# A change to a kernel

A Trainium2 kernel in raw Bass. Each change is traced through the code before it is run; then its result is given, and at the end why.

## The inputs

From the reference program:

~~~python
D_MODEL = 1024
BATCH = 1
SEQ = 1024
DEPTH = 1
DEC_BATCH = 8
DEC_SEQ = 4
PAST_LEN = 8192
PAGE_SIZE = 128
HEAD_DIM = 64
D_A = D_MODEL // 2
N_HEADS_A = D_A // HEAD_DIM
DILATED_PATTERNS = ((128, 1), (512, 4), (2048, 16))
MAX_WINDOW = max(w for w, _ in DILATED_PATTERNS)
BAND_BLOCK = 128
POOL_WINDOWS = (2, 4, 8, 16)
N_POOL_GROUPS = len(POOL_WINDOWS)
D_B = D_MODEL // 4
POOL_GROUP_DIM = D_B // N_POOL_GROUPS
POOL_BUF = max(POOL_WINDOWS) - 1
D_C = D_MODEL // 4
N_HEADS_C = D_C // HEAD_DIM
N_MEM = 256
D_MIX = D_A + D_B + D_C
D_IN = 3 * D_A + D_B + D_C
SPLITS = (D_A, 2 * D_A, 3 * D_A, 3 * D_A + D_B)
N_EXPERT_GROUPS = 4
EXPERTS_PER_GROUP = 8
TOP_K_INNER = 2
D_EXPERT = D_MODEL // 4
DN_ALPHA = (2.0 * DEPTH) ** 0.25
DN_BETA = (8.0 * DEPTH) ** -0.25
LN_EPS = 1e-5
ATTN_SCALE = HEAD_DIM ** -0.5
kernel_name = "hymba_dilated_pool_hmoe_step"
~~~

The reference program's inputs, by name, type and shape:

~~~text
x_prompt: float32 [1, 1024, 1024]
x_sample: float32 [8, 4, 1024]
cache_win_k: float32 [1, 8, 2048, 8, 64]
cache_win_v: float32 [1, 8, 2048, 8, 64]
state_pool: float32 [1, 8, 15, 256]
cache_mem_k: float32 [1, 8, 256, 4, 64]
cache_mem_v: float32 [1, 8, 256, 4, 64]
mem_prompt: float32 [1, 256, 1024]
w_in: float32 [1, 1024, 2048]
w_mem_kv: float32 [1, 1024, 512]
w_pool: float32 [1, 4, 64, 64]
pool_scale: float32 [1, 256]
w_o: float32 [1, 1024, 1024]
ln1_g: float32 [1, 1024]
ln1_b: float32 [1, 1024]
ln2_g: float32 [1, 1024]
ln2_b: float32 [1, 1024]
w_r1: float32 [1, 1024, 4]
b_r1: float32 [1, 4]
w_r2: float32 [1, 4, 1024, 8]
b_r2: float32 [1, 4, 8]
w_gate: float32 [1, 4, 8, 1024, 256]
w_up: float32 [1, 4, 8, 1024, 256]
w_down: float32 [1, 4, 8, 256, 1024]
~~~

## The kernel

This version passes the check below. Parts that the changes do not touch are left out, as marked.

~~~python
from contextlib import ExitStack
import concourse.bass as bass
# ... lines 3 to 8 stand in the diff
AX = mybir.AxisListType
P = 128
D = 1024
KT = D // P
SEQ = 1024
DB, DT = 8, 4
SMP = DB * DT
TOK = SEQ + SMP
CH = SEQ // P + 1
HD = 64
HA, HC = 8, 4
D_A, D_B, D_C = 512, 256, 256
N_MEM = 256
WB = 2048
PB = 15
PATTERNS = ((128, 1), (512, 4), (2048, 16))
NG, EPG = 4, 8
NE = NG * EPG
DE = 256
ALPHA = 2.0 ** 0.25
EPS = 1e-5
QS = -(HD ** -0.5)
MASKED = 1e30
FAR = [16 * j + t for j in range((WB - 512) // 16) for t in range(DT)]
NEAR = list(range(WB - 512, WB))
ROWS = FAR + NEAR
# ... lines 35 to 40 stand in the diff
BLOCKS = NPAIR // CAP
def distance_bias(dist):
# ... lines 43 to 77 left out
        self.eng, self.sem, self.n = eng, sem, 0
# ... lines 79 to 82 left out
def build(nc, I, O):
    ctx = ExitStack()
# ... lines 85 to 91 stand in the diff
        h1_d = nc.dram_tensor("h1_d", [TOK, D], F32, kind="Internal").ap()
        pair_d = nc.dram_tensor("pair_d", [NPAIR, D], F32, kind="Internal").ap()
        def at(off, *dims):
            n = int(np.prod(dims))
            v = AR[:, off:off + n]
            if len(dims) == 2:
                v = v.rearrange("p (a b) -> p a b", a=dims[0])
            elif len(dims) == 3:
                v = v.rearrange("p (a b c) -> p a b c", a=dims[0], b=dims[1])
            elif len(dims) == 4:
                v = v.rearrange("p (a b c d) -> p a b c d", a=dims[0], b=dims[1], c=dims[2])
            return v
        def bank(n):
            return PS[:, 512 * n:512 * n + 512]
        ident, tri, ones, iota = (CS[:, P * n:P * n + P] for n in range(4))
        pool_inv = CS[:, 4 * P:4 * P + 34].rearrange("p (a b) -> p a b", a=2)
        tok1 = CS[:, 4 * P + 34:4 * P + 34 + CH]
        valid = CS[:, 4 * P + 34 + CH:4 * P + 34 + 2 * CH]
        QT, KTT, QC, UH = at(0, 4, TOK), at(4224, 4, TOK), at(8448, 2, TOK), 16
        V = at(10560, CH, D_A)
        KM, VM = at(15168, 2, N_MEM), at(15680, 2, D_C)
        UP = at(16192, 2, UH + SEQ)
        US = at(16192 + 2 * (UH + SEQ), 2, DB, PB + DT)
        USF = at(16192 + 2 * (UH + SEQ), 2 * DB, PB + DT)
        SS = at(16192, 2, 960)
# ... lines 117 to 125 stand in the diff
        PTS = at(18576 + 6 * TOK, 2, 8, P)
# ... lines 127 to 130 left out
        SBIAS = at(49808, 960)
        DG = [at(50768 + 2 * P * s, 2, P) for s in range(2)]
        KN = at(51280, 512)
# ... lines 134 to 148 stand in the diff
        XG = [at(30864 + D * s, D) for s in range(2)]
        XGT = [at(32912 + D * s, KT, P) for s in range(2)]
# ... lines 151 to 157 stand in the diff
        BN = ST[:, 300:300 + 24].rearrange("p (c s) -> p c s", c=2)
# ... lines 159 to 166 left out
        EB = at(35365, BLOCKS).bitcast(U32)
# ... lines 168 to 183 stand in the diff
        s_rd, s_dg, s_inv = sem("s_rd"), sem("s_dg"), sem("s_inv")
# ... lines 185 to 191 stand in the diff
        s_h1d = sem("s_h1d")
# ... lines 193 to 201 left out
        s_gb2, s_ah = sem("s_gb2"), sem("s_ah")
        s_yp = [sem(f"s_yp{i}") for i in range(3)]
        s_fp, s_zero = sem("s_fp"), sem("s_zero")
        s_f, s_f1, s_fz, s_fo, s_std2, s_nr2 = (sem(n) for n in ("s_f", "s_f1", "s_fz", "s_fo", "s_std2", "s_nr2"))
# ... lines 206 to 214 left out
            return eng.If(eng.value_load(FLAG[0:1, 0:1], min_val=0, max_val=1) > 0)
# ... lines 216 to 253 stand in the diff
        unit_items = []
        for u, (kind, hp, i) in enumerate(units):
# ... lines 256 to 258 left out
        NI = len(items)
        def item_done(eng, n):
            if n % 2 == 0:
                eng.wait_ge(s_Td, n // 2 + 1)
            else:
                eng.wait_ge(s_Ta, n // 2 + 1)
        extra = {u: [] for u in range(-1, NU)}
        extra[-1] = [("knew",)]
        sample_steps = ([("pool", j) for j in range(5)] + [("ss", s) for s in range(6)] + [("st", 0, 0), ("st", 0, 1)]
                        + [("ss", 6), ("ss", 7), ("pv", 0, 0), ("pv", 0, 1), ("st", 1, 0), ("st", 1, 1)]
# ... lines 269 to 277 stand in the diff
        x_before = [sum(len(extra[w]) for w in range(-1, u)) for u in range(NU)]
        ring_user = [e for e in xlist if e[0] in ("ss", "pv", "ms", "mpv")]
        ring_no = {e: n for n, e in enumerate(ring_user)}
# ... lines 281 to 289 left out
        def load_table(sp, hp):
# ... lines 291 to 297 stand in the diff
            off = RING[n % 2]
            if e[0] == "ss":
                return [at(off, 4, 4 * KC)], [I["winkT"][e[1]].rearrange("p a n -> p a n")]
            if e[0] == "pv":
                dst = at(off, 2, 4, 512)
                to, srcs = [], []
# ... lines 304 to 317 left out
        def load_gu(sp, e, j):
            for w, d in (("w_gate", WG), ("w_up", WU)):
                src = I[w][bass.ds(e, 1)].rearrange("o (k p) n -> p (o k) n", p=P)
                sp.dma_start(d[j], src).then_inc(s_g[j], 16)
        def load_dn(sp, e, j):
            src = I["w_down"][bass.ds(e, 1)].rearrange("o (k p) n -> p (o k) n", p=P)
            sp.dma_start(WD[j], src).then_inc(s_wd[j], 16)
        def load_expert(sp, e, j):
            load_gu(sp, e, j)
            load_dn(sp, e, j)
        R0 = 13600 + 324
        RM, RMP = at(R0, CH, NE), at(R0 + 288, CH, NE)
        RE = [at(R0 + 576, CH, NE), at(R0 + 864, CH, NE)]
        RL = at(R0 + 1152, CH, NE)
        RANK = at(17800, CH, NE)
        RX = at(R0 + 1440, CH, NE)
        RV = AR[:, 9216:9216 + 2 * CH * 96].rearrange("p (k c n) -> p k c n", k=2, c=CH)
        OH = [at(32912 + P * s, P) for s in range(4)]
        IDX = at(34960, 3 * NE).bitcast(U32)
        IDF = at(35056, 3 * NE)
        def transposed_out(eng, copy, n):
# ... lines 339 to 347 left out
        GS = IDF[:, 2 * NE:3 * NE]
        @block.sync
        def _(sp):
# ... lines 351 to 386 stand in the diff
                    load_table(sp, 3)
# ... lines 388 to 392 left out
                if n == 1:
                    proj_done(sp, NPROJ - 1)
                    sp.dma_start(O["kT"].rearrange("(m p) n -> p m n", p=P), KTT[:, :, 0:SEQ]).then_inc(s_store, 16)
                    sp.dma_start(O["v"].rearrange("(c p) n -> p c n", p=P), V[:, 0:CH - 1, :]).then_inc(s_store, 16)
                    sp.dma_start(O["kmT"].rearrange("(m p) n -> p m n", p=P), KM).then_inc(s_store, 16)
                    sp.dma_start(O["vm"].rearrange("(m p) n -> p m n", p=P), VM).then_inc(s_store, 16)
                    sp.dma_start(O["uT"].rearrange("(m p) n -> p m n", p=P), UP[:, :, UH + SEQ - PB:UH + SEQ]).then_inc(s_store, 16)
                    sp.wait_ge(s_state, 48)
                    sp.dma_start(O["poolT_s"], USF[:, :, DT:DT + PB]).then_inc(s_store, 16)
                    for b in range(DB):
                        sp.dma_start(O["win_v_s"][b, WB - DT:WB, :], V[DT * b:DT * b + DT, CH - 1, :]).then_inc(s_store, 16)
                    sp.wait_ge(s_xe, xnum[("knew",)] + 1)
                    for b in range(DB):
# ... lines 406 to 413 stand in the diff
            sp.wait_ge(s_store, 16 * (6 + 2 * DB))
            for v, n in (("ln1_g", 0), ("ln1_b", 1)):
                sp.dma_start(GB[:, n, :], I[v].unsqueeze(0).broadcast_to([P, D])).then_inc(s_gb, 16)
            sp.dma_start(WRT, I["w_r"].rearrange("(k p) e -> p k e", p=P)).then_inc(s_gb, 16)
            sp.dma_start(RT[:, 0:36], I["b_r"].unsqueeze(0).broadcast_to([P, 36])).then_inc(s_gb, 16)
            def store_h1(c):
                sp.wait_ge(s_h1, c + 1)
                sp.dma_start(h1_d[c * P:c * P + rows(c), :], H1[0:rows(c), c, :]).then_inc(s_h1d, 16)
            for c in range(CH):
# ... lines 423 to 438 stand in the diff
                    sp.wait_ge(s_gu, i * 4 + (j - 3))
# ... lines 440 to 442 left out
            with overflow(sp):
                sp.wait_ge(s_y, NE)
                sp.wait_ge(o_eb, 1)
                with sp.Fori(0, BLOCKS) as b:
                    e = sp.value_load(EB[0:1, bass.ds(b, 1)], min_val=0, max_val=NE - 1)
                    sp.wait_ge(o_free, b + 1)
                    for w, d in (("w_gate", WG), ("w_up", WU), ("w_down", WD)):
                        sp.dma_start(d[0], I[w][bass.ds(e, 1)].rearrange("o (k p) n -> p (o k) n", p=P)).then_inc(o_w, 16)
                sp.wait_ge(o_s, 16 * BLOCKS)
# ... lines 452 to 458 stand in the diff
            def store_y(c):
                sp.wait_ge(s_fo, c + 1)
                sp.wait_ge(s_fp, c + 1)
                sp.dma_start(O["y"][c * P:c * P + rows(c), :], RF[c % 3][0:rows(c), :]).then_inc(s_out[c % 3], 16)
            for c in range(CH):
# ... lines 464 to 467 left out
                sp.dma_start(YP[c % 3][0:rows(c), :, :], pr[c * P:c * P + rows(c), :, :]).then_inc(s_yp[c % 3], 16)
# ... lines 469 to 474 left out
            for i in range(2):
                sp.wait_ge(s_copy[i], 16 * DB * 2)
        @block.tensor
# ... lines 478 to 499 stand in the diff
            def scores(u):
# ... lines 501 to 503 left out
                if kind == "c" and units[u - 2][0] == "c":
                    pe.wait_ge(s_exp, 2 * (u - 1))
# ... lines 506 to 516 left out
            def transposes(n):
                u, blocks, _ = items[n]
# ... lines 519 to 547 left out
            def x_step(e, u):
# ... lines 549 to 582 left out
                elif e[0] == "st":
                    _, g, hf = e
# ... lines 585 to 589 left out
                elif e[0] == "pv":
                    _, g, p = e
# ... lines 592 to 627 left out
            for u in range(NU):
# ... lines 629 to 633 left out
                        values(n - 1)
# ... lines 635 to 653 stand in the diff
                m = rows(c)
# ... lines 655 to 661 left out
            def router(c):
                m = rows(c)
                if c == 0:
                    pe.wait_ge(s_gb, 64)
# ... lines 666 to 732 left out
            with overflow(pe):
                pe.wait_ge(s_yd, NE)
                pe.wait_ge(s_ya, NE)
                with pe.Fori(0, BLOCKS) as b:
# ... lines 737 to 753 left out
                    for n in range(2):
                        for f in range(2):
                            last = mm(bank(4 + n), AT[0][:, f, :], WD[0][:, f, 512 * n:512 * n + 512], f == 0, f == 1)
                    last.then_inc(o_y, 1)
            with pe.Else():
# ... lines 759 to 771 stand in the diff
                    transposed_out(act, nc.scalar.copy, n).then_inc(s_Ta, 1)
            def exps(u, s):
# ... lines 774 to 780 left out
                src = sp[:, 0:w] if kind == "w" else PS[:, score_at(u, s):score_at(u, s) + w]
                nc.scalar.activation(sp[:, 0:w], src, ACT.Exp, scale=-1.0, bias=MN[:, x:x + 1],
                                     accum_out=DEN[:, x:x + 1]).then_inc(s_exp, 1)
# ... lines 784 to 800 left out
            for u in range(NU):
# ... lines 802 to 806 left out
                for j, n in enumerate(mine):
# ... lines 808 to 810 left out
                    for s in range(2):
                        if not small and j == min(2 * s, len(mine) - 1):
# ... lines 813 to 819 stand in the diff
                    act.wait_ge(s_ht, 2 * c + hf + 1)
                    if c >= 2:
                        act.wait_ge(s_rt, c - 1)
                    nc.scalar.copy(H1T[c % 2][:, 4 * hf:4 * hf + 4, 0:m],
                                   bank(4 + hf).rearrange("p (j n) -> p j n", j=4)[:, :, 0:m]).then_inc(s_hte, 1)
            for c in range(CH):
                m = rows(c)
# ... lines 827 to 836 stand in the diff
            act.wait_ge(s_rx, 1)
# ... lines 838 to 854 left out
            def y_half(i, j, first):
# ... lines 856 to 859 left out
                nc.scalar.activation(YS[j % 2][:, 0:512], PS[:, 2048 + 1024 * (j % 2):2048 + 1024 * (j % 2) + 512], ACT.Copy,
                                     scale=GS[:, bass.ds(e, 1)]).then_inc(s_ya, 1)
# ... lines 862 to 875 left out
            with overflow(act):
                with act.Fori(0, BLOCKS) as b:
# ... lines 878 to 883 left out
                    nc.scalar.activation(YS[0][:, 0:512], bank(4), ACT.Copy, scale=OLF[:, 2:3]).then_inc(o_ya, 1)
# ... lines 885 to 894 left out
        def _(dve):
            step = Steps(dve, s_dve)
# ... lines 897 to 910 stand in the diff
                    for hp in range(4):
                        for s in range(2):
                            r = slice(64 * s, 64 * s + 64)
                            last = V_.tensor_copy(QBD[r, g, hp, :, (2 * hp + s) * DT:(2 * hp + s) * DT + DT],
                                                  QT[r, hp, SEQ + 16 * g:SEQ + 16 * g + 16].rearrange("p (b t) -> p b t", t=DT))
                for hp in range(2):
                    for s in range(2):
                        for o in range(2):
                            r = slice(64 * s, 64 * s + 64)
                            c = o * 16 + (2 * hp + s) * DT
                            last = V_.tensor_copy(QBM[r, hp, :, c:c + DT].rearrange("p (b o) t -> p b o t", o=2)[:, :, o, :],
                                                  QC[r, hp, SEQ:TOK].rearrange("p (b o t) -> p b o t", o=2, t=DT)[:, :, o, :])
                last.then_inc(s_srd, 1)
# ... lines 924 to 942 left out
            def inverse(u):
                dve.wait_ge(s_exp, 2 * u + 2)
                V_.reciprocal(RD[:, 2 * u:2 * u + 2], DEN[:, 2 * u:2 * u + 2]).then_inc(s_rd, 1)
            def o_out(u):
# ... lines 947 to 951 left out
                V_.tensor_tensor(CAT[:, hp + (0 if kind == "w" else 6), i * P:i * P + P], b[:, 0:P], INV,
                                 ALU.mult).then_inc(s_OB, 1)
            def affine2(c):
                r = RF[c % 3][0:rows(c), 0:LN_SPLIT]
# ... lines 956 to 963 stand in the diff
                V_.tensor_scalar(p[:, 0:w], p[:, 0:w], SRD[:, g:g + 1], None, ALU.mult).then_inc(s_srd, 1)
            def x_out(e):
# ... lines 966 to 968 left out
                if e[0] == "knew":
                    V_.tensor_copy(KN[0:SMP, :], bx[0:SMP, :]).then_inc(s_xe, 1)
                elif e[0] == "pool":
                    if e[1] < 4:
                        t, hf = e[1] // 2, e[1] % 2
                        V_.tensor_scalar(CAT[:, 4 + t, 512 * hf:512 * hf + 512], bx, PSC[:, t:t + 1], None, ALU.mult).then_inc(s_xe, 1)
# ... lines 975 to 991 left out
                elif e[0] == "st":
                    _, g, hf = e
# ... lines 994 to 1033 left out
            for u in range(NU):
# ... lines 1035 to 1038 left out
                for j, n in enumerate(mine):
# ... lines 1040 to 1042 left out
                    for s in range(2):
                        if u + 2 < NU and j == min(2 * s, len(mine) - 1):
# ... lines 1045 to 1055 stand in the diff
                if c == 0:
                    dve.wait_ge(s_gb, 64)
                step(V_.tensor_tensor(h, h, GB[0:rows(c), 0, :], ALU.mult))
                V_.tensor_tensor(h, h, GB[0:rows(c), 1, :], ALU.add).then_inc(s_h1, 1)
            for c in range(CH):
                m = rows(c)
                dve.wait_ge(s_mix, c + 1)
# ... lines 1063 to 1069 left out
                step(last)
                V_.bn_aggr(MV[0:m, c, 0:2], BN[0:m, 0, :]).then_inc(s_r, 1)
# ... lines 1072 to 1080 stand in the diff
            step(V_.tensor_copy(LG[0:SMP, 8, :], bank(6)[0:SMP, 288:324]))
            dve.wait_ge(s_gb, 64)
# ... lines 1083 to 1248 left out
        @block.gpsimd
# ... lines 1250 to 1256 stand in the diff
            def sums(u, a, b, n, ap):
                step(G.tensor_tensor(ap(a, 0, 1, n), ap(u, 0, 1, n), ap(u, 0, 0, n - 1), ALU.add))
# ... lines 1259 to 1261 left out
            def prompt_ap(x, t0, lo, hi):
                return x[:, t0:2, lo:hi]
# ... lines 1264 to 1284 stand in the diff
                    pool.wait_ge(s_O, u - 1)
# ... lines 1286 to 1288 left out
            pool.wait_ge(s_mix, CH)
# ... lines 1290 to 1295 left out
            def await_(sem_, count):
# ... lines 1297 to 1327 left out
            with overflow(pool):
                with pool.Fori(0, BLOCKS) as b:
# ... lines 1330 to 1336 left out
                    pool.sem_inc(o_free, 1)
            with pool.Else():
                pool.nop()
            for c in range(CH):
                r = RF[c % 3][0:rows(c), LN_SPLIT:D]
# ... lines 1342 to 1349 stand in the diff
    a = {n: np.asarray(v) for n, v in i.items()}
    x = np.concatenate([a["x_prompt"].reshape(SEQ, D), a["x_sample"].reshape(SMP, D)])
# ... lines 1352 to 1385 left out
~~~

## The check

Each version is built for the chip and then run in the instruction-level simulator with its race detector on. The run must end, and the outputs must be finite and agree with the reference within bounds. A version can fail by a data race, a semaphore race, a deadlock, NaN or inf, wrong values, a read of memory that it has not written, or a refusal by the build. The simulator fills memory that was never written with NaN and refuses most reads of bytes that still belong to an earlier tile. The race detector takes semaphore waits and drains, with what follows from them, as order. Queue order serves between TensorE's matmuls and transposes, except in the row-tile case below; on another engine it does not order a compute instruction's write after an earlier compute instruction's read, whatever the distance. It also counts as data races, when nothing orders them, two engines on one PSUM bank and 32-partition quadrant, reads included; two matmuls from different row tiles of one tiling mode into one bank and quadrant; and two Pool instructions in which different Q7 cores both read or both write the same 16 partitions, the cores being counted from each operand's start partition. A wait on an engine's compute instruction covers its earlier compute instructions. Most reads of SBUF or PSUM bytes last written under another tensor's name are refused, padding included.

## Change 1, to the kernel above

~~~diff
--- before.py
+++ after.py
@@ -3,6 +3,7 @@
 import numpy as np
 from concourse import mybir
 F32 = mybir.dt.float32
+F32R = mybir.dt.float32r
 U32 = mybir.dt.uint32
 ALU = mybir.AluOpType
 ACT = mybir.ActivationFunctionType
@@ -35,6 +36,8 @@
 NK = len(ROWS)
 KC = NK // 4
 NVT = NK // P
+ARENA = 51984
+COPIES_FIRST = 24
 CAP = 128
 LN_SPLIT = 320
 NPAIR = 2 * TOK
@@ -85,7 +88,21 @@
     with ctx:
         def sem(name):
             return ctx.enter_context(nc.semaphore(name))
-        AR = ctx.enter_context(nc.sbuf_tensor("arena", [P, 51920], F32))
+        def overlay(name, off, a, b, dtype=F32R):
+            with ExitStack() as place:
+                if off:
+                    place.enter_context(nc.sbuf_tensor(name + "_before", [P, off], F32))
+                t = place.enter_context(nc.sbuf_tensor(name, [P, a * b], dtype))
+            return t[:, :].rearrange("p (a b) -> p a b", a=a)
+        XF, XH, XL = (overlay("x_" + n, off, KT, TOK, t) for n, off, t in
+                      (("full", 18576, F32), ("high", 27024, F32R), ("low", 18576, F32R)))
+        WF, WH, WL = ([overlay(f"w_{n}{sl}", off + 8192 * sl, KT, 512, t) for sl in range(2)] for n, off, t in
+                      (("full", 35472, F32), ("high", 39568, F32R), ("low", 35472, F32R)))
+        WO, WOH, WOL = (overlay("wo_" + n, off, KT, D, t) for n, off, t in
+                        (("full", 27024, F32), ("high", 0, F32R), ("low", 27024, F32R)))
+        CATF, CATH, CATL = (overlay("cat_" + n, off, KT, TOK, t) for n, off, t in
+                           (("full", 18576, F32), ("high", 8448, F32R), ("low", 18576, F32R)))
+        AR = ctx.enter_context(nc.sbuf_tensor("arena", [P, ARENA], F32))
         PS = ctx.enter_context(nc.psum_tensor("psum", [P, 8 * 512], F32))
         CS = ctx.enter_context(nc.sbuf_tensor("consts", [P, 4 * P + 34 + 2 * CH], F32))
         ST = ctx.enter_context(nc.sbuf_tensor("stats", [P, 420], F32))
@@ -117,9 +134,7 @@
         CAT = at(18576, KT, TOK)
         PA = AR[:, 18576 + 6 * TOK:18576 + 6 * TOK + 2 * (UH + SEQ)].rearrange("p (a b) -> p a b", a=2)
         PBUF = AR[:, 18576 + 2 * TOK:18576 + 2 * TOK + 2 * (UH + SEQ)].rearrange("p (a b) -> p a b", a=2)
-        XT = at(27024, KT, TOK)
-        WR = [at(35472 + 4096 * s, KT, 512) for s in range(3)]
-        MT = at(47760, KT, N_MEM)
+        MT = at(39568, KT, N_MEM)
         RING = [27024, 27024 + 4096]
         SP = [at(x, 1024) for x in (35472, 36496, 37520, 38544, 41616, 42640)]
         PTB = [at(39568 + 512 * s, 4, P) for s in range(4)]
@@ -134,15 +149,14 @@
         INV = at(51792, P)
         OA = at(51280, 512)
         SA, SBF = at(27024 + 3584, 2, DB, PB + DT), at(31120 + 3584, 2, DB, PB + DT)
-        WO = at(27024, KT, D)
-        XR = [at(35472 + D * s, D) for s in range(2)]
-        GB = at(37520, 2, D)
-        H1 = at(0, CH, D)
-        H1T = [at(9216 + D * s, KT, P) for s in range(2)]
-        RB = [at(11264 + D * s, D) for s in range(2)]
-        WRT = at(13312, KT, 36)
+        H1 = at(35472, CH, D)
+        GB = at(44688, 2, D)
+        XR = [at(46736 + D * s, D) for s in range(2)]
+        RB = [at(48784 + D * s, D) for s in range(2)]
+        H1T = [at(50832, KT, P), at(16896, KT, P)]
+        WRT = at(17920, KT, 36)
         LG = at(13600, CH, 36)
-        SLOT = [39568, 45712, 18576, 24720]
+        SLOT = [0, 18576, 24720, 45712]
         WG = [at(s, KT, DE) for s in SLOT]
         WU = [at(s + 2048, KT, DE) for s in SLOT]
         WD = [at(s + 4096, 2, D) for s in SLOT]
@@ -151,7 +165,8 @@
         SIL = [at(13312 + 2048 + 256 * s, 2, P) for s in range(2)]
         AT = [at(13312 + 2560 + 256 * s, 2, P) for s in range(2)]
         YS = [at(9216 + D * s, D) for s in range(2)]
-        YP = [at(39568 + 2048 * s, 2, D) for s in range(3)]
+        GB2 = at(11264, 2, D)
+        YP = [at(24720 + 2048 * s, 2, D) for s in range(3)]
         RF = [at(18576 + D * s, D) for s in range(3)]
         MN, DEN, RD = ST[:, 0:96], ST[:, 96:192], ST[:, 192:288]
         SMN, SDEN, SRD = ST[:, 288:291], ST[:, 291:294], ST[:, 294:297]
@@ -168,16 +183,16 @@
         OPOS, OVAL = at(15872 + 512, 2, CH), at(15872 + 530, 2, CH, 4)
         OLF, OLI = at(16500, 4), at(16504, 2).bitcast(U32)
         OPRE = [at(16510, NE), at(16542, NE)]
-        OTMP = at(39568 + 6144, BLOCKS, NE)
+        OTMP = at(SLOT[1], BLOCKS, NE)
         s_const, s_bias = sem("s_const"), sem("s_bias")
         s_xk = [sem(f"s_xk{k}") for k in range(KT)]
         s_w = [sem(f"s_w{g}") for g in range(5)]
         s_mem, s_state = sem("s_mem"), sem("s_state")
-        s_proj = sem("s_proj")
+        s_proj, s_hi, s_lo = sem("s_proj"), sem("s_hi"), sem("s_lo")
         s_pe_d, s_pe_a = sem("s_pe_d"), sem("s_pe_a")
         s_copy = [sem(f"s_copy{i}") for i in range(2)]
         s_store = sem("s_store")
-        s_halo, s_pool = sem("s_halo"), sem("s_pool")
+        s_sum, s_pool = sem("s_sum"), sem("s_pool")
         s_tb = [sem(f"s_tb{i}") for i in range(2)]
         s_ring = [sem(f"s_ring{i}") for i in range(2)]
         s_S, s_min, s_exp = sem("s_S"), sem("s_min"), sem("s_exp")
@@ -185,7 +200,8 @@
         s_T, s_Td, s_Ta, s_PV, s_O, s_OB = sem("s_T"), sem("s_Td"), sem("s_Ta"), sem("s_PV"), sem("s_O"), sem("s_OB")
         s_xp, s_xe, s_sexp, s_smin, s_srd = sem("s_xp"), sem("s_xe"), sem("s_sexp"), sem("s_smin"), sem("s_srd")
         s_dve, s_pl, s_ac = sem("s_dve"), sem("s_pl"), sem("s_ac")
-        s_wo, s_gb, s_mix, s_r = sem("s_wo"), sem("s_gb"), sem("s_mix"), sem("s_r")
+        s_wo = [sem(f"s_wo{i}") for i in range(2)]
+        s_gb, s_mix, s_r = sem("s_gb"), sem("s_mix"), sem("s_r")
         s_x = [sem(f"s_x{i}") for i in range(2)]
         s_std, s_nrm, s_z, s_h1 = sem("s_std"), sem("s_nrm"), sem("s_z"), sem("s_h1")
         s_ht, s_hte, s_rt = sem("s_ht"), sem("s_hte"), sem("s_rt")
@@ -216,38 +232,72 @@
         def rows(c):
             return P if c < CH - 1 else SMP
         W_G = {"q": 0, "k": 1, "v": 2, "u": 3, "m": 4}
-        W_SLOT = [0, 1, 2, 0, 1]
+        W_SLOT = [0, 1, 0, 1, 0]
         proj = []
-        def proj_tile(dest3, wgrp, col):
-            w = WR[W_SLOT[W_G[wgrp]]]
-            return [(d, lambda k, c=col, w=w: w[:, k, c:c + P], lambda k, a=a, n=n: XT[:, k, a:a + n], W_G[wgrp], s, P, n)
+        def parts(high, low, *ix):
+            return tuple(t[(slice(None),) + ix] for t in (high, low))
+        def proj_tile(dest3, grp, col):
+            sl = W_SLOT[W_G[grp]]
+            return [(d, lambda k, c=col, sl=sl: parts(WH[sl], WL[sl], k, slice(c, c + P)),
+                     lambda k, a=a, n=n: parts(XH, XL, k, slice(a, a + n)), W_G[grp], s, P, n)
                     for d, a, n, s in dest3]
-        for m in range(4):
-            proj += proj_tile([(QT[:, m, 0:512], 0, 512, QS), (QT[:, m, 512:1024], 512, 512, QS)], "q", m * P)
-        for m in range(4):
-            proj += proj_tile([(QT[:, m, SEQ:TOK], SEQ, SMP, QS)], "q", m * P)
-        for m in range(4):
-            proj += proj_tile([(KTT[:, m, a:a + n], a, n, 1.0) for a, n in ((0, 512), (512, 512), (SEQ, SMP))], "k", m * P)
+        W3 = TOK // 3
+        for dest, grp, scale in ((QT, "q", QS), (KTT, "k", 1.0)):
+            for m in range(4):
+                proj += proj_tile([(dest[:, m, a:a + W3], a, W3, scale) for a in range(0, TOK, W3)], grp, m * P)
         for c in range(CH):
-            proj.append((V[0:rows(c), c, :], lambda k, c=c: XT[:, k, c * P:c * P + rows(c)],
-                         lambda k: WR[2][:, k, :], W_G["v"], 1.0, rows(c), 512))
+            proj.append((V[0:rows(c), c, :], lambda k, c=c: parts(XH, XL, k, slice(c * P, c * P + rows(c))),
+                         lambda k: parts(WH[0], WL[0], k, slice(0, 512)), W_G["v"], 1.0, rows(c), 512))
         for m in range(2):
-            proj += proj_tile([(UP[:, m, UH:UH + 512], 0, 512, 1.0), (UP[:, m, UH + 512:UH + SEQ], 512, 512, 1.0),
-                               (US[:, m, :, PB:PB + DT], SEQ, SMP, 1.0)], "u", m * P)
-        n_u = len(proj)
+            proj += proj_tile([(QC[:, m, a:a + W3], a, W3, QS) for a in range(0, TOK, W3)], "u", D_B + m * P)
         for m in range(2):
-            proj += proj_tile([(QC[:, m, a:a + n], a, n, QS) for a, n in ((0, 512), (512, 512), (SEQ, SMP))], "u", D_B + m * P)
+            proj += proj_tile([(UP[:, m, UH:UH + W3], 0, W3, 1.0), (UP[:, m, UH + W3:UH + 2 * W3], W3, W3, 1.0),
+                               ((UP[:, m, UH + 2 * W3:UH + SEQ], US[:, m, :, PB:PB + DT]), 2 * W3, W3, 1.0)], "u", m * P)
         n_x = len(proj)
         for m in range(2):
-            proj.append((KM[:, m, :], lambda k, m=m: WR[1][:, k, m * P:m * P + P], lambda k: MT[:, k, :], W_G["m"], 1.0, P, N_MEM))
+            proj.append((KM[:, m, :], lambda k, m=m: WF[0][:, k, m * P:m * P + P], lambda k: MT[:, k, :], W_G["m"], 1.0, P, N_MEM))
         for m in range(2):
-            proj.append((VM[:, m, :], lambda k, m=m: MT[:, k, m * P:m * P + P], lambda k: WR[1][:, k, 256:512], W_G["m"], 1.0, P, N_MEM))
+            proj.append((VM[:, m, :], lambda k, m=m: MT[:, k, m * P:m * P + P], lambda k: WF[0][:, k, 256:512], W_G["m"], 1.0, P, N_MEM))
         NPROJ = len(proj)
         last_of = {g: max(n for n, t in enumerate(proj) if t[3] == g) for g in range(5)}
+        def proj_out(n, copy):
+            d, _, _, _, _, m, w = proj[n]
+            src = bank(n % 8)[0:m, 0:w]
+            if isinstance(d, tuple):
+                copy(d[0], src[:, 0:w - SMP])
+                return copy(d[1], src[:, w - SMP:w].rearrange("p (b t) -> p b t", t=DT))
+            return copy(d, src)
         def proj_done(eng, n):
             eng.wait_ge(s_pe_d, n // 2 + 1)
             if n >= 1:
                 eng.wait_ge(s_pe_a, (n + 1) // 2)
+        splits = []
+        for k in range(KT):
+            splits += [(s_xk[k], 32, XF[:, k, :], XH[:, k, :], XL[:, k, :]),
+                       (s_xk[k], 32, WF[0][:, k, :], WH[0][:, k, :], WL[0][:, k, :])]
+        for g in (1, 2, 3):
+            sl = W_SLOT[g]
+            splits += [(s_w[g], 16) + tuple(t[sl][:, k:k + 2, :] for t in (WF, WH, WL)) for k in range(0, KT, 2)]
+        splits_of = {0: range(0, 2 * KT), 1: range(2 * KT, 2 * KT + 4), 2: range(2 * KT + 4, 2 * KT + 8), 3: range(2 * KT + 8, 2 * KT + 12)}
+        def rounded_part(act, j):
+            load, count, full, high, _ = splits[j]
+            act.wait_ge(load, count)
+            nc.scalar.copy(high, full).then_inc(s_hi, 1)
+        def rest(dve, j):
+            _, _, full, high, low = splits[j]
+            dve.wait_ge(s_hi, j + 1)
+            nc.vector.tensor_tensor(low, full, high.bitcast(F32), ALU.subtract).then_inc(s_lo, 1)
+        def splits_after(n):
+            for g in (2, 3):
+                q = n // 2 - (last_of[g - 2] // 2 + 1)
+                if 0 <= q < 4:
+                    return [splits_of[g][q]]
+            return []
+        def wo_parts(k):
+            return WO[:, k, :], WOH[:, k, :], WOL[:, k, :]
+        def cat_parts(c):
+            return tuple(t[:, :, c * P:c * P + rows(c)] for t in (CATF, CATH, CATL))
+        WO_SPLIT_AT = {44: (0, 1), 45: (2, 3), 46: (4, 5), 47: (6, 7)}
         units = [("w", hp, i) for hp in range(4) for i in range(8)] + [("c", hp, i) for hp in range(2) for i in range(8)]
         NU = len(units)
         items = []
@@ -269,9 +319,9 @@
                         + [("pv", 0, 2), ("pv", 0, 3), ("ot", 0)] + [("pv", 1, p) for p in range(4)] + [("ot", 1)])
         for j, e in enumerate(sample_steps):
             extra[32 - len(sample_steps) + j].append(e)
-        extra[34].append(("ms",))
-        extra[36].append(("mt",))
-        extra[38].append(("mpv",))
+        extra[32].append(("ms",))
+        extra[34].append(("mt",))
+        extra[36].append(("mpv",))
         xlist = [e for u in range(-1, NU) for e in extra[u]]
         xnum = {e: n for n, e in enumerate(xlist)}
         xbank = {e: 6 + (u + 1) % 2 for u in range(-1, NU) for e in extra[u]}
@@ -291,7 +341,7 @@
             if hp >= 2:
                 sp.wait_ge(s_min, 2 * 8 * (hp - 1))
             elif hp == 0:
-                proj_done(sp, last_of[2])
+                proj_done(sp, n_x - 1)
             for s in range(2):
                 sp.dma_start(TB[hp % 2][s], I["c_table"][2 * hp + s]).then_inc(s_tb[hp % 2], 16)
         def ring_load(n, e):
@@ -351,36 +401,33 @@
             xv = I["xT"].rearrange("(k p) n -> p k n", p=P)
             wv = I["w_in"].rearrange("(k p) n -> p k n", p=P)
             for k in range(KT):
-                sp.dma_start(XT[:, k, :], xv[:, k, :]).then_inc(s_xk[k], 16)
-                sp.dma_start(WR[0][:, k, :], wv[:, k, 0:512]).then_inc(s_xk[k], 16)
+                sp.dma_start(XF[:, k, :], xv[:, k, :]).then_inc(s_xk[k], 16)
+                sp.dma_start(WF[0][:, k, :], wv[:, k, 0:512]).then_inc(s_xk[k], 16)
                 if k == 1:
                     sp.dma_start(CS[:, :], I["c_small"]).then_inc(s_const, 16)
-            sp.dma_start(WR[1], wv[:, :, 512:1024]).then_inc(s_w[1], 16)
-            sp.dma_start(WR[2], wv[:, :, 1024:1536]).then_inc(s_w[2], 16)
-            sp.dma_start(MT, I["memT"].rearrange("(k p) n -> p k n", p=P)).then_inc(s_mem, 16)
-            sp.dma_start(SBIAS, I["c_sample"]).then_inc(s_bias, 16)
+            sp.dma_start(WF[1], wv[:, :, 512:1024]).then_inc(s_w[1], 16)
             sp.dma_start(USF[:, :, 0:PB], I["stateT"]).then_inc(s_state, 16)
             sp.dma_start(WPL2[:, :, :], I["w_pool"].rearrange("(m h) c e -> (h c) m e", h=2)).then_inc(s_state, 16)
             sp.dma_start(PSC, I["pool_scale"]).then_inc(s_state, 16)
             copies = [(t, b, r) for t in "kv" for b in range(DB) for r in range(2)]
             half = (WB - DT) // 2
-            for n, (t, b, r) in enumerate(copies):
-                if n == 5:
-                    proj_done(sp, last_of[0])
-                    sp.dma_start(WR[0], wv[:, :, 1536:2048]).then_inc(s_w[3], 16)
-                if n == 14:
-                    proj_done(sp, last_of[1])
-                    sp.dma_start(WR[1], I["w_mem_kv"].rearrange("(k p) n -> p k n", p=P)).then_inc(s_w[4], 16)
+            def copy_cache(n):
+                t, b, r = copies[n]
                 if n >= 2:
                     sp.wait_ge(s_copy[n % 2], 16 * (n // 2))
                 sp.dma_start(O["win_" + t + "_s"][b, r * half:(r + 1) * half, :],
                              I["cache_win_" + t][b, DT + r * half:DT + (r + 1) * half, :]).then_inc(s_copy[n % 2], 16)
-                if n == 26:
-                    load_table(sp, 0)
-            load_table(sp, 1)
+            for n in range(COPIES_FIRST):
+                copy_cache(n)
+            load_table(sp, 0)
+            sp.dma_start(SBIAS, I["c_sample"]).then_inc(s_bias, 16)
             for n, e in enumerate(ring_user):
                 if n == 0:
                     proj_done(sp, n_x - 1)
+                if n >= 1 and COPIES_FIRST + n - 1 < len(copies):
+                    copy_cache(COPIES_FIRST + n - 1)
+                if n == 1:
+                    load_table(sp, 1)
                 if n == 2:
                     load_table(sp, 2)
                 if n == 7:
@@ -406,8 +453,8 @@
                         sp.dma_start(O["win_k_s"][b, WB - DT:WB, :], KN[DT * b:DT * b + DT, :]).then_inc(s_store, 16)
             sp.wait_ge(s_xp, len(xlist))
             wo = I["w_o"].rearrange("(k p) n -> p k n", p=P)
-            sp.dma_start(WO[:, :, 0:512], wo[:, :, 0:512]).then_inc(s_wo, 16)
-            sp.dma_start(WO[:, :, 512:1024], wo[:, :, 512:1024]).then_inc(s_wo, 16)
+            sp.dma_start(WO[:, 0:4, :], wo[:, 0:4, :]).then_inc(s_wo[0], 16)
+            sp.dma_start(WO[:, 4:8, :], wo[:, 4:8, :]).then_inc(s_wo[1], 16)
             item_done(sp, NI - 1)
             item_done(sp, NI - 2)
             sp.wait_ge(s_OB, NU)
@@ -423,16 +470,15 @@
                 if c >= 2:
                     sp.wait_ge(s_r, c - 1)
                 sp.dma_start(XR[c % 2][0:rows(c), :], I["x"][c * P:c * P + rows(c), :]).then_inc(s_x[c % 2], 16)
-                if c == 3:
-                    load_expert(sp, 0, 0)
-                if c == 5:
-                    load_expert(sp, 1, 1)
                 if c >= 3:
                     store_h1(c - 3)
+            sp.wait_ge(s_mix, CH)
+            load_expert(sp, 0, 0)
             for c in range(CH - 3, CH):
                 store_h1(c)
-            sp.wait_ge(s_mix, CH)
+            load_expert(sp, 1, 1)
             load_expert(sp, 2, 2)
+            sp.wait_ge(s_rt, CH)
             load_expert(sp, 3, 3)
             with sp.Fori(1, NE // 4) as i:
                 for j in range(4):
@@ -452,7 +498,7 @@
             with sp.Else():
                 sp.nop()
             for v, n in (("ln2_g", 0), ("ln2_b", 1)):
-                sp.dma_start(GB[:, n, :], I[v].unsqueeze(0).broadcast_to([P, D])).then_inc(s_gb2, 16)
+                sp.dma_start(GB2[:, n, :], I[v].unsqueeze(0).broadcast_to([P, D])).then_inc(s_gb2, 16)
             sp.wait_ge(s_ys[0], 16 * (NE // 2))
             sp.wait_ge(s_ys[1], 16 * (NE // 2))
             pr = pair_d.rearrange("(k n) d -> n k d", k=2)
@@ -478,22 +524,30 @@
         def _(pe):
             def mm(out, lhsT, rhs, start, stop):
                 return nc.tensor.matmul(out, lhsT, rhs, start=start, stop=stop, skip_group_check=True)
+            def product(n, k):
+                _, lt, rh, g, _, m, w = proj[n]
+                out, l, r = bank(n % 8)[0:m, 0:w], lt(k), rh(k)
+                if g == 4:
+                    return mm(out, l, r, k == 0, k == KT - 1)
+                mm(out, l[0], r[0], k == 0, False)
+                mm(out, l[0], r[1], False, False)
+                return mm(out, l[1], r[0], False, k == KT - 1)
             for k in range(KT):
-                pe.wait_ge(s_xk[k], 32)
+                pe.wait_ge(s_lo, 2 * k + 2)
                 for n in range(8):
-                    _, lt, rh, _, _, m, w = proj[n]
-                    last = mm(bank(n)[0:m, 0:w], lt(k), rh(k), k == 0, k == KT - 1)
+                    last = product(n, k)
                     if k == KT - 1:
                         last.then_inc(s_proj, 1)
             for n in range(8, NPROJ):
-                _, lt, rh, g, _, m, w = proj[n]
-                if g:
-                    pe.wait_ge(s_w[g], 16)
+                g = proj[n][3]
+                if 1 <= g < 4:
+                    pe.wait_ge(s_lo, splits_of[g][-1] + 1)
                 if g == 4:
+                    pe.wait_ge(s_w[4], 16)
                     pe.wait_ge(s_mem, 16)
                 proj_done(pe, n - 8)
                 for k in range(KT):
-                    last = mm(bank(n % 8)[0:m, 0:w], lt(k), rh(k), k == 0, k == KT - 1)
+                    last = product(n, k)
                 last.then_inc(s_proj, 1)
             proj_done(pe, NPROJ - 1)
             pe.wait_ge(s_const, 16)
@@ -635,19 +689,20 @@
                 for e in extra[u]:
                     x_step(e, u)
             values(NI - 1)
-            item_done(pe, NI - 1)
-            item_done(pe, NI - 2)
-            pe.wait_ge(s_xe, len(xlist))
-            pe.wait_ge(s_wo, 32)
-            pe.wait_ge(s_exp, 2 * NU)
+            pe.wait_ge(s_OB, NU)
             def mix(c):
                 if c >= 2:
                     pe.wait_ge(s_r, c - 1)
                 m = rows(c)
+                pe.wait_ge(s_lo, len(splits) + KT + c + 1)
                 for n in range(2):
+                    o = PS[0:m, 1024 * (c % 2) + 512 * n:1024 * (c % 2) + 512 * n + 512]
                     for k in range(KT):
-                        last = mm(PS[0:m, 1024 * (c % 2) + 512 * n:1024 * (c % 2) + 512 * n + 512],
-                                  CAT[:, k, c * P:c * P + m], WO[:, k, 512 * n:512 * n + 512], k == 0, k == KT - 1)
+                        cat_h, cat_l = (t[:, k, :] for t in cat_parts(c)[1:])
+                        wo_h, wo_l = (t[:, 512 * n:512 * n + 512] for t in wo_parts(k)[1:])
+                        mm(o, cat_h, wo_h, k == 0, False)
+                        mm(o, cat_h, wo_l, False, False)
+                        last = mm(o, cat_l, wo_h, False, k == KT - 1)
                 last.then_inc(s_mix, 1)
             def h1_transposes(c):
                 pe.wait_ge(s_h1, c + 1)
@@ -759,13 +814,13 @@
                 pe.nop()
         @block.scalar
         def _(act):
+            for j in range(splits_of[1][-1] + 1):
+                rounded_part(act, j)
             for n in range(1, NPROJ, 2):
-                d, _, _, _, scale, m, w = proj[n]
                 act.wait_ge(s_proj, n + 1)
-                src = bank(n % 8)[0:m, 0:w]
-                if len(d.shape) == 3:
-                    src = src.rearrange("p (b t) -> p b t", t=DT)
-                nc.scalar.activation(d, src, ACT.Copy, scale=scale).then_inc(s_pe_a, 1)
+                proj_out(n, lambda to, src: nc.scalar.activation(to, src, ACT.Copy, scale=proj[n][4])).then_inc(s_pe_a, 1)
+                for j in splits_after(n):
+                    rounded_part(act, j)
             def evac(n):
                 if n % 2:
                     act.wait_ge(s_T, n + 1)
@@ -813,7 +868,20 @@
                             exps(u + 1, s)
                 for e in extra[u]:
                     x_act(e)
+                for k in WO_SPLIT_AT.get(u, ()):
+                    act.wait_ge(s_wo[k // 4], 16)
+                    act.wait_ge(s_S, 2 * 32)
+                    act.wait_ge(s_store, 16 * (6 + 2 * DB))
+                    full, high, _ = wo_parts(k)
+                    nc.scalar.copy(high, full).then_inc(s_hi, 1)
             spread(NU - 1)
+            def cat_rounded(c):
+                act.wait_ge(s_OB, NU)
+                act.wait_ge(s_xe, len(xlist))
+                full, high, _ = cat_parts(c)
+                nc.scalar.copy(high, full).then_inc(s_hi, 1)
+            cat_rounded(0)
+            cat_rounded(1)
             def h1t_copy(c):
                 m = rows(c)
                 for hf in range(2):
@@ -827,10 +895,10 @@
                 act.wait_ge(s_r, c + 1)
                 nc.scalar.activation(MV[0:m, c, 2:3], MV[0:m, c, 1:2], ACT.Sqrt, bias=EPSC[0:m, :]).then_inc(s_std, 1)
                 act.wait_ge(s_nrm, c + 1)
-                if c == 0:
-                    act.wait_ge(s_store, 16 * (6 + 2 * DB))
                 nc.scalar.activation(H1[0:m, c, :], RB[c % 2][0:m, :], ACT.Identity, scale=MV[0:m, c, 2:3],
                                      bias=MV[0:m, c, 3:4]).then_inc(s_z, 1)
+                if c + 2 < CH:
+                    cat_rounded(c + 2)
                 if c >= 1:
                     h1t_copy(c - 1)
             h1t_copy(CH - 1)
@@ -897,14 +965,33 @@
             V_ = nc.vector
             step(V_.memset(EPSC, EPS))
             step(V_.memset(UP[:, :, 0:UH], 0.0))
+            for j in range(splits_of[1][-1] + 1):
+                rest(dve, j)
             for n in range(0, NPROJ, 2):
-                d, _, _, _, scale, m, w = proj[n]
                 dve.wait_ge(s_proj, n + 1)
-                src = bank(n % 8)[0:m, 0:w]
-                if len(d.shape) == 3:
-                    src = src.rearrange("p (b t) -> p b t", t=DT)
-                V_.tensor_scalar(d, src, scale, None, ALU.mult).then_inc(s_pe_d, 1)
+                proj_out(n, lambda to, src: V_.tensor_scalar(to, src, proj[n][4], None, ALU.mult)).then_inc(s_pe_d, 1)
+                for j in splits_after(n):
+                    rest(dve, j)
             proj_done(dve, NPROJ - 1)
+            def pool_differences():
+                dve.wait_ge(s_sum, 1)
+                for t in range(2):
+                    for g in range(2):
+                        r = slice(64 * g, 64 * g + 64)
+                        src = (PA, PBUF)[g]
+                        step(V_.tensor_tensor(PA[r, t, UH:UH + 16], src[r, t, UH:UH + 16], pool_inv[r, t, 0:16], ALU.mult))
+                        step(V_.tensor_tensor(PA[r, t, UH:UH + 16], PA[r, t, UH:UH + 16], UP[r, t, UH:UH + 16], ALU.subtract))
+                        last = V_.scalar_tensor_tensor(PA[r, t, UH + 16:UH + SEQ], src[r, t, UH + 16:UH + SEQ], pool_inv[r, t, 16:17],
+                                                       UP[r, t, UH + 16:UH + SEQ], ALU.mult, ALU.subtract)
+                last.then_inc(s_pool, 1)
+                dve.wait_ge(s_sum, 2)
+                for t in range(2):
+                    for g in range(2):
+                        r = slice(64 * g, 64 * g + 64)
+                        src = (SA, SBF)[g]
+                        last = V_.scalar_tensor_tensor(SA[r, t, :, PB:PB + DT], src[r, t, :, PB:PB + DT], pool_inv[r, t, 16:17],
+                                                       US[r, t, :, PB:PB + DT], ALU.mult, ALU.subtract)
+                last.then_inc(s_pool, 1)
             def sample_queries():
                 step(V_.memset(at(47760, 1536), 0.0))
                 for g in range(2):
@@ -956,8 +1043,8 @@
                 dve.wait_ge(s_fz, c + 1)
                 if c == 0:
                     dve.wait_ge(s_gb2, 32)
-                step(V_.tensor_tensor(r, r, GB[0:rows(c), 0, 0:LN_SPLIT], ALU.mult))
-                V_.tensor_tensor(r, r, GB[0:rows(c), 1, 0:LN_SPLIT], ALU.add).then_inc(s_fo, 1)
+                step(V_.tensor_tensor(r, r, GB2[0:rows(c), 0, 0:LN_SPLIT], ALU.mult))
+                V_.tensor_tensor(r, r, GB2[0:rows(c), 1, 0:LN_SPLIT], ALU.add).then_inc(s_fo, 1)
             def normalise(g, w, p):
                 dve.wait_ge(s_sexp, g + 1)
                 step(V_.reciprocal(SRD[:, g:g + 1], SDEN[:, g:g + 1]))
@@ -1045,11 +1132,23 @@
                             mins(u + 2, s)
                         if u and j == s == 0:
                             o_out(u - 1)
+                if u == 2:
+                    sample_queries()
                 if u == 3:
-                    sample_queries()
+                    pool_differences()
                 for e in extra[u]:
                     x_out(e)
+                for k in WO_SPLIT_AT.get(u, ()):
+                    full, high, low = wo_parts(k)
+                    dve.wait_ge(s_hi, len(splits) + k + 1)
+                    V_.tensor_tensor(low, full, high.bitcast(F32), ALU.subtract).then_inc(s_lo, 1)
             o_out(NU - 1)
+            def cat_rest(c):
+                full, high, low = cat_parts(c)
+                dve.wait_ge(s_hi, len(splits) + KT + c + 1)
+                V_.tensor_tensor(low, full, high.bitcast(F32), ALU.subtract).then_inc(s_lo, 1)
+            cat_rest(0)
+            cat_rest(1)
             def affine(c):
                 h = H1[0:rows(c), c, :]
                 dve.wait_ge(s_z, c + 1)
@@ -1072,9 +1171,9 @@
                 dve.wait_ge(s_std, c + 1)
                 step(V_.reciprocal(MV[0:m, c, 2:3], MV[0:m, c, 2:3]))
                 V_.scalar_tensor_tensor(MV[0:m, c, 3:4], MV[0:m, c, 0:1], -1.0, MV[0:m, c, 2:3], ALU.mult, ALU.mult).then_inc(s_nrm, 1)
-                if c:
-                    affine(c - 1)
-            affine(CH - 1)
+                affine(c)
+                if c + 2 < CH:
+                    cat_rest(c + 2)
             step(V_.memset(LG, 0.0))
             dve.wait_ge(s_rt, CH)
             step(V_.tensor_copy(LG[:, 0:8, :].rearrange("p c e -> p (c e)"), bank(6)[:, 0:288]))
@@ -1250,7 +1349,15 @@
         def _(pool):
             step = Steps(pool, s_pl)
             G = nc.gpsimd
-            proj_done(pool, n_u - 1)
+            wv = I["w_in"].rearrange("(k p) n -> p k n", p=P)
+            proj_done(pool, last_of[0])
+            G.dma_start(WF[0], wv[:, :, 1024:1536]).then_inc(s_w[2], 16)
+            proj_done(pool, last_of[1])
+            G.dma_start(WF[1], wv[:, :, 1536:2048]).then_inc(s_w[3], 16)
+            proj_done(pool, last_of[2])
+            G.dma_start(WF[0], I["w_mem_kv"].rearrange("(k p) n -> p k n", p=P)).then_inc(s_w[4], 16)
+            G.dma_start(MT, I["memT"].rearrange("(k p) n -> p k n", p=P)).then_inc(s_mem, 16)
+            proj_done(pool, n_x - 1)
             pool.wait_ge(s_state, 48)
             pool.wait_ge(s_dve, 2)
             pool.wait_ge(s_const, 16)
@@ -1264,21 +1371,9 @@
             def sample_ap(x, t0, lo, hi):
                 return x[:, t0, :, lo:hi] if t0 else x[:, :, :, lo:hi]
             sums(UP, PA, PBUF, UH + SEQ, prompt_ap)
-            for t in range(2):
-                for g in range(2):
-                    r = slice(64 * g, 64 * g + 64)
-                    src = (PA, PBUF)[g]
-                    step(G.tensor_tensor(PA[r, t, UH:UH + 16], src[r, t, UH:UH + 16], pool_inv[r, t, 0:16], ALU.mult))
-                    step(G.tensor_scalar(PA[r, t, UH + 16:UH + SEQ], src[r, t, UH + 16:UH + SEQ], pool_inv[r, t, 16:17], None, ALU.mult))
-            G.tensor_tensor(PA[:, :, UH:UH + SEQ], PA[:, :, UH:UH + SEQ], UP[:, :, UH:UH + SEQ], ALU.subtract).then_inc(s_pool, 1)
-            proj_done(pool, n_x - 1)
+            pool.sem_inc(s_sum, 1)
             sums(US, SA, SBF, PB + DT, sample_ap)
-            for t in range(2):
-                for g in range(2):
-                    r = slice(64 * g, 64 * g + 64)
-                    src = (SA, SBF)[g]
-                    step(G.tensor_scalar(SA[r, t, :, PB:PB + DT], src[r, t, :, PB:PB + DT], pool_inv[r, t, 16:17], None, ALU.mult))
-            G.tensor_tensor(SA[:, :, :, PB:PB + DT], SA[:, :, :, PB:PB + DT], US[:, :, :, PB:PB + DT], ALU.subtract).then_inc(s_pool, 1)
+            pool.sem_inc(s_sum, 1)
             for u in range(NU):
                 pool.wait_ge(s_rd, u + 1)
                 if u >= 2:
@@ -1342,8 +1437,8 @@
                 pool.wait_ge(s_fz, c + 1)
                 if c == 0:
                     pool.wait_ge(s_gb2, 32)
-                step(G.tensor_tensor(r, r, GB[0:rows(c), 0, LN_SPLIT:D], ALU.mult))
-                G.tensor_tensor(r, r, GB[0:rows(c), 1, LN_SPLIT:D], ALU.add).then_inc(s_fp, 1)
+                step(G.tensor_tensor(r, r, GB2[0:rows(c), 0, LN_SPLIT:D], ALU.mult))
+                G.tensor_tensor(r, r, GB2[0:rows(c), 1, LN_SPLIT:D], ALU.add).then_inc(s_fp, 1)
 _OUT = {"y": (TOK, D), "kT": (D_A, SEQ), "v": (SEQ, D_A), "uT": (D_B, PB), "kmT": (D_C, N_MEM), "vm": (N_MEM, D_C),
         "win_k_s": (DB, WB, D_A), "win_v_s": (DB, WB, D_A), "poolT_s": (P, 2 * DB, PB)}
 def laid_out(i):
~~~

### Trace

1. Hunks in order.
- `F32R`; `ARENA = 51984` (was 51920); `COPIES_FIRST = 24`.
- `overlay`: new tensors `XF/XH/XL`, `WF/WH/WL`, `WO/WOH/WOL`, `CATF/CATH/CATL`, allocated and freed before `AR`.
- `XT`, `WR` removed; `MT` moves to 39568.
- `H1`, `GB`, `XR`, `RB`, `H1T`, `WRT`, `SLOT` move; `GB2` is new; `YP`, `OTMP` move.
- Semaphores: `s_hi`, `s_lo`, `s_sum` added; `s_wo` becomes a pair.
- `proj` rebuilt with width `W3 = 352` and two weight slots; `proj_out`, `splits` added.
- `extra` steps "ms", "mt", "mpv" move to units 32, 34, 36.
- `load_table(0)` waits for `n_x - 1`.
- SP: loads into `XF`, `WF`; cache copies reordered; `WO` loaded in k halves; expert loads moved.
- PE: three matmuls per product; four waits before `mix` become `s_OB >= NU`.
- ACT: rounding copies; the `s_store` wait moves.
- DVE: remainders, `pool_differences`, `cat_rest`; `affine(c)` in the same trip.
- Pool: weight DMAs, `sem_inc(s_sum)`, `GB2`.

2. Addresses. Each overlay is placed behind a filler of `off` words and freed at once, so it starts at the arena's word `off` if `AR` takes the same base. In words: `XF`/`XL` 18576–27024, `XH` 27024–35472, `WF[0]`/`WL[0]` 35472–39568, `WH[0]` 39568–43664, `WF[1]`/`WL[1]` 43664–47760, `WH[1]` 47760–51856, `WO`/`WOL` 27024–35216, `WOH` 0–8192, `CATH` 8448–16896, `CATF`/`CATL` 18576–27024. The largest end, 51856, lies inside 51984.

3. Space. Arena 51984 × 4 = 207,936 B; `CS` 564 × 4 = 2,256 B; `ST` 420 × 4 = 1,680 B; sum 211,872 B. The Trainium skill ("SBUF — State Buffer") gives about 208 KiB usable. The margin is about 1,000 B after a growth of 256 B. Allocations such as `WPL2` are on lines left out, so the total cannot be closed.

4. Operand legality. `nc.scalar.copy(high, full)` and `tensor_tensor(low, ...)` write float32r SBUF tensors from ACT and DVE; the Trainium skill does not say whether these engines may. The DMAs target the F32 overlays (`XF`, `WF`, `WO`), so none casts. In `product`, groups 0–3 pair F32R with F32R, and group 4 pairs `WF[0]` with `MT`, both F32. Widths 352 and 512 fit one bank.

5. Projection counts. q is n = 0..11, k 12..23, v 24..32, QC 33..38, UP 39..44; `n_x` = 45, `NPROJ` = 49; `last_of` = 11, 23, 32, 44, 48. `splits` has 16 + 12 = 28 entries. ACT and DVE first run j = 0..19. `pe.wait_ge(s_lo, 2 * k + 2)` gives 2 at k = 0 and 16 at k = 7, covering the x and w splits of that k. Group 1 waits for `s_lo >= 20`.

6. `splits_after`. For g = 2, q = n//2 − 6: ACT (n = 13..19) and DVE (n = 12..18) run splits 20..23. For g = 3, q = n//2 − 12: n = 24..31 run splits 24..27. Could the DVE stall? After n = 12 it waits for `s_hi >= 21`, which ACT raises after n = 13 and `s_w[2]`. Pool issues that DMA after `proj_done(pool, 11)`: `s_pe_d >= 6`, `s_pe_a >= 6`, both reached earlier. PE's n = 20 needs `s_pe_d >= 7`, raised by n = 12 before that wait. Group 2 needs `s_lo >= 24`, done after n = 18; group 3 needs 28, done after n = 30. No cycle forms.

7. Names in the projection. `XF` is written by DMA, read by ACT, then read by DVE and overwritten as `XL` after `s_hi`; PE reads `XL` and `XH` under the names that wrote them. `WF[0]` is rewritten by DMA before each new read. `MT` (39568–41616, over `WH[0]`) is written through the arena by `G.dma_start(MT, ...)` after `proj_done(pool, 32)` and read through the arena. Each of these reads matches its last writer.

8. `WO`. The DMA writes `wo_full`; ACT reads it after `s_wo[k // 4]`; DVE reads it after `s_hi >= 28 + k + 1` and writes `WOL`. `WOH` covers `QT` and `KTT`; the copy waits for `s_S >= 64` and for `s_store >= 16 * 22`, which includes the `kT` store. SP issues the DMA after `s_xp >= len(xlist)`, now reachable at unit 36, ahead of unit 44. The names agree here too.

9. `CATF`. Who writes words 18576–27024 before `cat_rounded(0)`? `CAT = at(18576, KT, TOK)` stands unchanged as a view of `AR`, tensor "arena". Its writers are printed:
`V_.tensor_tensor(CAT[:, hp + (0 if kind == "w" else 6), i * P:i * P + P], b[:, 0:P], INV, ALU.mult).then_inc(s_OB, 1)` and `V_.tensor_scalar(CAT[:, 4 + t, 512 * hf:512 * hf + 512], ...)`.
The new reader is `full, high, _ = cat_parts(c)` with `nc.scalar.copy(high, full)`, where `full` is `CATF[:, :, 0:128]`, tensor "cat_full". No printed line writes through `CATF`; it appears only in `cat_parts`, as a source. The waits `s_OB >= 48` and `s_xe >= len(xlist)` order the read after the writes but change no name. The check refuses most reads of bytes last written under another tensor's name. At c = 0 the read covers k = 0, columns 0..127, written by `o_out(0)` under "arena". This holds on every schedule.

10. Does anything earlier meet the same rule or a race? `PA` (24912 onward) and `PBUF` (20688 onward) sit over `XL`; Pool starts `sums` after `proj_done(pool, 44)`. The printed first line of `sums` writes `a` over 1..n; the remaining lines are left out, so whether a column still holding `x_low` is read cannot be settled. `SA` and `SBF` over `XH` are in the same position. `pool.sem_inc(s_sum, 1)` follows `sums`, and its worth as a completion signal depends on the body of `Steps` and on the last line of `sums`, both left out. In `pool_differences` the `scalar_tensor_tensor` writes columns 32 onward, disjoint from the stepped ones, with all inputs starting at `r`.

11. `load_table(sp, 0)` and `SBIAS` (49808–50768, over `WH[1]`) follow `proj_done(sp, 44)`, after the last reader of slot 1. `memset(at(47760, 1536))` comes after `proj_done(dve, 48)`. The copies: 24 first, then n = 1..8 of `ring_user` give 24..31, so each `s_copy` reaches 16 × 16 = `16 * DB * 2`.

12. After the finding. `mix(c)` waits for `s_lo >= 36 + c + 1`: 37 at c = 0 and 45 at c = 8, matching `cat_rest`. `load_expert(sp, 0, 0)` at 0–6144 and slot 1 at 18576 follow `s_mix >= CH`. Slot 3 (45712–51856) covers `GB`, `XR`, `RB`, `H1T[0]` and follows `s_rt >= CH`. `H1` at 35472–44688 is written after `s_nrm`, downstream of `mix`. These stand behind the read in step 9.

13. Weighing. The projection's counts and names close. A build refusal (space margin about 1,000 B, float32r outputs) or a race at `s_sum` would come earlier, but both rest on unseen lines or unstated rules. The read of `CATF` in `cat_rounded(0)`, of bytes last written through the arena view `CAT`, follows from printed lines and is certain once reached. The forecast is a refused read of bytes that hold another tensor's data.

Verdict before the run: it reads memory that it has not written, or goes out of bounds (chance of passing: 14 in 100).

### Result

The version read memory that it had not written, or went out of bounds.

~~~text
RuntimeError: Attempt to read data for sbuf tensor cat_full (id: 30) accessed memory that's potentially conflicting with
  - arena (line 105, 
~~~

## Trying a fix

Step 9 found this fault. The refused tensor `cat_full` is `CATF`, read in `cat_rounded`; its conflicting owner, `arena (line 105, ` where the message is cut, is the name under which `CAT` was written. The full part has to be read through `CAT`.

~~~diff
--- before.py
+++ after.py
@@ -297,5 +297,5 @@
             return WO[:, k, :], WOH[:, k, :], WOL[:, k, :]
         def cat_parts(c):
-            return tuple(t[:, :, c * P:c * P + rows(c)] for t in (CATF, CATH, CATL))
+            return tuple(t[:, :, c * P:c * P + rows(c)] for t in (CAT, CATH, CATL))
         WO_SPLIT_AT = {44: (0, 1), 45: (2, 3), 46: (4, 5), 47: (6, 7)}
         units = [("w", hp, i) for hp in range(4) for i in range(8)] + [("c", hp, i) for hp in range(2) for i in range(8)]
~~~

`CAT` has the same words and shape as `CATF`, so both `cat_rounded` and `cat_rest` read under the writing name. `CATL` overwrites only chunk c after `s_hi`; chunk c + 2 still belongs to the arena. No count or allocation changes. The risk is a fault behind this read: arena tiles over `CATH` and `WOL`, such as `RV` and `XG`, whose complete writing rests on left-out lines. A pass is more likely than not. Chance of passing: 76 in 100.

The patched version was refused by the build.

~~~text
DOES NOT COMPILE: (TensorTensor: I-6879)Source Kernel "kernel:"File "kernel.py",line 1149 [INTERNAL_ERROR] [NCC_IBIR228] State buffer allocation failed: total size of tensors that need to be allocated in state buffer to execute I-6879 exceeds state buffer per-partition capacity.
Total accessed bytes per partition: 275528
Tensor details:
arena: 207936 Bytes per Partition and total of: 26615808 Bytes in SB
cat_high: 33792 Bytes per Partition and total of: 4325376 Bytes in SB
cat_low: 33792 Bytes per Partition and total of: 4325376 Bytes in SB
SB partition size: 229376
[cut]
~~~

### A second try, on top of the first

The first cause is not contradicted; its patch fell short, because the build refused it before the read could be run. `cat_rest` now names three tensors in one instruction: `arena` 207936, `cat_high` 33792 and `cat_low` 33792 bytes, 275520 together; the message counts 275528 against 229376. Even `cat_rounded`, with `arena` and one overlay, needs 241728. Beside the arena 21440 bytes remain. With `CAT` as the source, `CATL` in place over it and the arena kept whole, the overlays have to be smaller tensors. One pair per k, 4224 bytes each, gives 216384 and keeps the k-major addresses; chunk-sized ones would not cover the same bytes. `mix` names no arena operand, and group 4, with `MT` and `WF[0]`, needs 224320, so neither needs the same cure.

~~~diff
--- before.py
+++ after.py
@@ -101,6 +101,6 @@
         WO, WOH, WOL = (overlay("wo_" + n, off, KT, D, t) for n, off, t in
                         (("full", 27024, F32), ("high", 0, F32R), ("low", 27024, F32R)))
-        CATF, CATH, CATL = (overlay("cat_" + n, off, KT, TOK, t) for n, off, t in
-                           (("full", 18576, F32), ("high", 8448, F32R), ("low", 18576, F32R)))
+        CATH, CATL = ([overlay(f"cat_{n}{k}", off + TOK * k, 1, TOK) for k in range(KT)] for n, off in
+                      (("high", 8448), ("low", 18576)))
         AR = ctx.enter_context(nc.sbuf_tensor("arena", [P, ARENA], F32))
         PS = ctx.enter_context(nc.psum_tensor("psum", [P, 8 * 512], F32))
@@ -296,6 +296,7 @@
         def wo_parts(k):
             return WO[:, k, :], WOH[:, k, :], WOL[:, k, :]
-        def cat_parts(c):
-            return tuple(t[:, :, c * P:c * P + rows(c)] for t in (CAT, CATH, CATL))
+        def cat_parts(k, c):
+            cols = slice(c * P, c * P + rows(c))
+            return CAT[:, k, cols], CATH[k][:, 0, cols], CATL[k][:, 0, cols]
         WO_SPLIT_AT = {44: (0, 1), 45: (2, 3), 46: (4, 5), 47: (6, 7)}
         units = [("w", hp, i) for hp in range(4) for i in range(8)] + [("c", hp, i) for hp in range(2) for i in range(8)]
@@ -699,5 +700,5 @@
                     o = PS[0:m, 1024 * (c % 2) + 512 * n:1024 * (c % 2) + 512 * n + 512]
                     for k in range(KT):
-                        cat_h, cat_l = (t[:, k, :] for t in cat_parts(c)[1:])
+                        cat_h, cat_l = cat_parts(k, c)[1:]
                         wo_h, wo_l = (t[:, 512 * n:512 * n + 512] for t in wo_parts(k)[1:])
                         mm(o, cat_h, wo_h, k == 0, False)
@@ -879,6 +880,8 @@
                 act.wait_ge(s_OB, NU)
                 act.wait_ge(s_xe, len(xlist))
-                full, high, _ = cat_parts(c)
-                nc.scalar.copy(high, full).then_inc(s_hi, 1)
+                for k in range(KT):
+                    full, high, _ = cat_parts(k, c)
+                    last = nc.scalar.copy(high, full)
+                last.then_inc(s_hi, 1)
             cat_rounded(0)
             cat_rounded(1)
@@ -1145,7 +1148,9 @@
             o_out(NU - 1)
             def cat_rest(c):
-                full, high, low = cat_parts(c)
                 dve.wait_ge(s_hi, len(splits) + KT + c + 1)
-                V_.tensor_tensor(low, full, high.bitcast(F32), ALU.subtract).then_inc(s_lo, 1)
+                for k in range(KT):
+                    full, high, low = cat_parts(k, c)
+                    last = V_.tensor_tensor(low, full, high.bitcast(F32), ALU.subtract)
+                last.then_inc(s_lo, 1)
             cat_rest(0)
             cat_rest(1)
~~~

Each ACT or DVE instruction now names the arena and at most two tensors of 4224 bytes, below 229376, and the addresses do not move. Eight instructions replace one per chunk, but only the last increments, so `s_hi` and `s_lo` keep their counts and cover the earlier ones. The risk is what the refused read hid: later arena tiles over `CATH` and `WOL` that may be read before they are fully written. A pass is more likely than not. Chance of passing: 73 in 100.

The patched version passed the check.

The patched version passed, though it was not run on a chip; the two edits were run only together. By the code the same words are read and written under the same waits, so the mended name quiets the check. The `CATF` overlay and the single instruction per chunk are given up. The last forecast's "Each ACT or DVE instruction now names the arena" is false: the `WO` splits name overlays of 32768 bytes each and not the arena.

## Why change 1 failed

The deciding rule is the check's: most reads of SBUF or PSUM bytes last written under another tensor's name are refused. Before the change `mix` read `CAT` itself, the view through which the words were written.

The message names no instruction. The reader is likely the copy in `cat_rounded(0)`, since the other reader, `cat_rest`, waits for that copy through `s_hi`. The copy waits for `s_OB >= NU` and `s_xe >= len(xlist)`, so by the code the read gets the intended values. Only the checker objects (not run on a chip).

The build refusal came with the first try, not with the change. Its rule, from the message: the tensors that one instruction names must together fit the state buffer's capacity per partition. Each tensor counts whole, however few of its bytes are read, and overlaid tensors are added up although they share addresses. The change as first written kept the arena out of the instructions that split `CAT`.

The trace in hindsight. One count is false: step 1 says that four waits before `mix` become `s_OB >= NU`, but the diff removes five (two `item_done`, `s_xe`, `s_wo`, `s_exp`). It did not bear on the result. In step 9 "Its writers are printed" is too wide: neither printed line writes columns 1024 to 1055 of `CAT`, so the writers of those columns stand on left-out lines. The read at c = 0 covers only columns 0 to 127, so the finding holds without them. Step 9 decided it by asking who writes words 18576 to 27024 under the name "cat_full" and finding only writers through `CAT`.

Step 2 assumed that the overlays and `AR` share a base; the message confirms the overlap for `cat_full`. Steps 3 and 4 left space and float32r outputs open; the build accepted both in the version with the change alone. Step 3 adds up the tensors that stay allocated, so it could not show the limit on a single instruction that the first try met.

Step 10 rested on left-out lines of `sums` and `Steps`, and step 12 stood behind the refused read. The patched version ran through both and passed, which says nothing about the chip. The trace named no second fault.

To carry over. When a change lays a newly named tensor over bytes of an existing one, check for every read of the shared bytes, by either name, that the last line that wrote them before it used the same name. A semaphore wait orders the read but does not change which name wrote the bytes last. When an edit brings another tensor into an instruction, add up the full sizes of all the SBUF tensors that it names.
